# A change to a kernel

A Trainium2 kernel in Tile. Each change is traced through the code before it is run; then its result is given, and at the end why.

## The inputs

From the reference program:

~~~python
D_MODEL = 2048
BATCH = 1
SEQ = 512
DEPTH = 2
N_META = 16
CHUNK = 128
SUB = 16
EPS = 1e-6
RET_HEADS = 8
RET_DK = 128
RET_DV = 256
RET_QK = RET_HEADS * RET_DK
RET_W = RET_HEADS * RET_DV
ROPE_BASE = 10000.0
S5_W = 1024
S5_GH = 16
S5_G = S5_W // S5_GH
S5_P = 64
DT_MIN = 1e-3
DT_MAX = 1e-1
GLA_HEADS = 4
GLA_DK = 256
GLA_DV = 512
GLA_QK = GLA_HEADS * GLA_DK
GLA_W = GLA_HEADS * GLA_DV
GLA_RANK = 16
GLA_TAU = 16.0
IN_AB = 2 * RET_QK + 2 * RET_W + 2 * S5_W
OUT_AB = RET_W + S5_W
IN_C = 2 * GLA_QK + 2 * GLA_W + GLA_RANK
N_EVEN = (DEPTH + 1) // 2
N_ODD = DEPTH // 2
kernel_name = "hybrid_retention_s5_gla_meta"
_drawn_inputs = setup_inputs
def setup_inputs(seed: int = 0) -> dict:
    key = jax.random.key(seed)
    ks = jax.random.split(key, 24)
    f32 = jnp.float32
    def nrm(k, shape, scale):
        return jax.random.normal(k, shape, f32) * scale
    return {
        "x": nrm(ks[0], (BATCH, SEQ, D_MODEL), 1.0),
        "meta": nrm(ks[1], (N_META, D_MODEL), 1.0),
        "norm_ab_w": 1.0 + nrm(ks[2], (N_EVEN, D_MODEL), 0.02),
        "w_in_ab": nrm(ks[3], (N_EVEN, D_MODEL, IN_AB), D_MODEL ** -0.5),
        "ret_norm_w": 1.0 + nrm(ks[4], (N_EVEN, RET_W), 0.02),
        "s5_lam_re": -0.5 + nrm(ks[5], (N_EVEN, S5_G, S5_P), 0.01),
        "s5_lam_im": math.pi * jnp.arange(S5_P, dtype=f32) + nrm(ks[6], (N_EVEN, S5_G, S5_P), 0.01),
        "s5_log_dt": jax.random.uniform(ks[7], (N_EVEN, S5_G), f32, math.log(DT_MIN), math.log(DT_MAX)),
        "s5_b_re": nrm(ks[8], (N_EVEN, S5_G, S5_P, S5_GH), (2 * S5_GH) ** -0.5),
        "s5_b_im": nrm(ks[9], (N_EVEN, S5_G, S5_P, S5_GH), (2 * S5_GH) ** -0.5),
        "s5_c_re": nrm(ks[10], (N_EVEN, S5_G, S5_GH, S5_P), S5_P ** -0.5),
        "s5_c_im": nrm(ks[11], (N_EVEN, S5_G, S5_GH, S5_P), S5_P ** -0.5),
        "s5_d": nrm(ks[12], (N_EVEN, S5_W), 1.0),
        "s5_w_glu": nrm(ks[13], (N_EVEN, S5_W, S5_W), S5_W ** -0.5),
        "w_out_ab": nrm(ks[14], (N_EVEN, OUT_AB, D_MODEL), OUT_AB ** -0.5),
        "norm_c_w": 1.0 + nrm(ks[15], (N_ODD, D_MODEL), 0.02),
        "w_in_c": nrm(ks[16], (N_ODD, D_MODEL, IN_C), D_MODEL ** -0.5),
        "gla_w_gate": nrm(ks[17], (N_ODD, GLA_RANK, GLA_QK), GLA_RANK ** -0.5),
        "gla_b_gate": nrm(ks[18], (N_ODD, GLA_QK), 0.1),
        "gla_norm_w": 1.0 + nrm(ks[19], (N_ODD, GLA_W), 0.02),
        "w_out_c": nrm(ks[20], (N_ODD, GLA_W, D_MODEL), GLA_W ** -0.5),
        "final_norm_w": 1.0 + nrm(ks[21], (D_MODEL,), 0.02),
    }
def setup_inputs(seed=0):
    import zlib
    import numpy as np
    out = dict(_drawn_inputs(seed))
    spreads = {}
    factors = {'ret_norm_w': 5.05,
     's5_lam_re': 64.0,
     's5_lam_im': 38.4,
     's5_log_dt': 38.736,
     's5_b_re': 54.208,
     's5_b_im': 53.624,
     's5_c_re': 54.256,
     's5_c_im': 54.384,
     'norm_c_w': 2.833,
     'gla_b_gate': 2.754,
     'gla_norm_w': 18.443,
     'final_norm_w': 7.649}
    for name, (base, spread) in spreads.items():
        noise = np.random.default_rng([zlib.crc32(name.encode()), seed]).standard_normal(out[name].shape)
        drawn = base * np.exp(spread * noise) if base else spread * noise
        out[name] = __import__('jax').numpy.asarray(drawn.astype(out[name].dtype))
    for name, factor in factors.items():
        out[name] = (out[name] * factor).astype(out[name].dtype)
    return out
~~~

## The kernel

This version passes the check below. Parts that the changes do not touch are left out, as marked.

~~~python
import math
from contextlib import ExitStack
import numpy as np
import concourse.bass as bass
import concourse.tile as tile
from concourse import mybir
from concourse._compat import with_exitstack
F32 = mybir.dt.float32
F32R = mybir.dt.float32r
I32 = mybir.dt.int32
AF = mybir.ActivationFunctionType
ALU = mybir.AluOpType
AX = mybir.AxisListType
PSUM = bass.MemoryType.PSUM
DRAM = bass.MemoryType.DRAM
P = 128
D = 2048
KT = D // P
META = 16
SEQ = 512
L = META + SEQ
HALF = L // 2
NCH = SEQ // P
EPS = 1e-6
RH, RDK, RDV = 8, 128, 256
GH, GDK, GDV = 4, 256, 512
NG, GC, NP = 64, 16, 64
T = 8
NC8 = L // T
NPAIR = NG // 2
C_Q, C_K, C_V, C_ZA, C_U, C_ZB = 0, 1024, 2048, 4096, 6144, 7168
D_Q, D_K, D_V, D_Z, D_G = 0, 1024, 2048, 4096, 6144
GR = 16
MAGIC = 12582912.0
# ... lines 35 to 65 left out
def tile_hybrid(ctx: ExitStack, tc: tile.TileContext, d: dict, out: bass.AP, dbg=None):
    nc = tc.nc
    V, A, PE, G = nc.vector, nc.scalar, nc.tensor, nc.gpsimd
    dma = nc.sync.dma_start
    dmab = nc.gpsimd.dma_start
    es = ctx.enter_context
    cpool = es(tc.tile_pool(name="cpool", bufs=1, side="left"))
    wpool = es(tc.tile_pool(name="wpool", bufs=3, side="left"))
    xpool = es(tc.tile_pool(name="xpool", bufs=1, side="left"))
    dpool = es(tc.tile_pool(name="dpool", bufs=1, space=DRAM))
    psm = es(tc.tile_pool(name="psm", bufs=2, space=PSUM))
    psx = es(tc.tile_pool(name="psx", bufs=4, space=PSUM))
    def mx(name):
        return psx.tile([P, 512], F32, name=name, tag="mx")
    def tap(key, src, row0=None, n=None):
        if dbg is not None and key in dbg:
            dst = dbg[key]
            dma(dst if row0 is None else dst[row0:row0 + n], src)
    cst = cpool.tile([P, P + GC], F32, name="cst")
    ident = cst[:, :P]
    hmask = cst[:, P:P + GC]
    NV = 64
    voff = {}
    wv0 = cpool.tile([P, KT], F32, name="wv0")
    wv = cpool.tile([P, NV], F32, name="wv")
    def vec(nm, k):
        if nm == "norm_ab_w":
            return wv0[:, k:k + 1]
        return wv[:, voff[nm] + k:voff[nm] + k + 1]
    rb = cpool.tile([P, L], F32, name="rb")
    zcol = cpool.tile([P, 1], F32, name="zcol")
    V.memset(zcol, 0.0)
    def rsqrt(pool, ms, shape, np_, tag):
        v = pool.tile(shape, F32, name="rs_v", tag=tag + "v")
        V.tensor_scalar(v[:np_], ms, EPS, None, op0=ALU.add)
        y = pool.tile(shape, F32, name="rs_y", tag=tag + "y", bufs=2)
        V.tensor_scalar(y.bitcast(I32)[:np_], v.bitcast(I32)[:np_], -0.5, 1597463007.0, op0=ALU.mult, op1=ALU.add)
        for _ in range(3):
            t = pool.tile(shape, F32, name="rs_t", tag=tag + "t")
            V.scalar_tensor_tensor(t[:np_], y[:np_], -0.5, y[:np_], op0=ALU.mult, op1=ALU.mult)
            V.tensor_tensor(t[:np_], t[:np_], v[:np_], op=ALU.mult)
            y2 = pool.tile(shape, F32, name="rs_y", tag=tag + "y", bufs=2)
            V.scalar_tensor_tensor(y2[:np_], t[:np_], 1.5, y[:np_], op0=ALU.add, op1=ALU.mult)
            y = y2
        return y
    WPRI = 3000
    def panel_steps(res, wsrc, row0, col, xs, tok0=0, x0=None, wpri=1):
        nk = len(xs)
        x0 = tok0 if x0 is None else x0
        at = psm.tile([P, 2, 512], F32, name="acc", tag="mm")
        if tok0 == 0:
            acc = at[:, :, :HALF]
            runs = [(acc[:, hf, :], slice(x0 + hf * HALF, x0 + (hf + 1) * HALF)) for hf in range(2)]
        else:
            acc = halves(at[:, 0, :])
            runs = [(at[:, 0, :], slice(x0, x0 + SEQ))]
        CK = 4
        def load(kc):
            with tc.high_priority(offset=wpri * WPRI):
                wr = wpool.tile([P, CK, P], F32, name="wr")
                r = row0 + kc * CK * P
                dma(wr, wsrc[r:r + CK * P, col:col + P].rearrange("(k p) m -> p k m", p=P))
            with tc.high_priority(offset=WPRI):
                wh = wpool.tile([P, CK, P], F32R, name="wh")
                wl = wpool.tile([P, CK, P], F32R, name="wl")
                A.copy(wh, wr)
                V.tensor_tensor(wl, wr, wh.bitcast(F32), op=ALU.subtract)
            return wh, wl
        for kc in range(nk // CK):
            wh, wl = load(kc)
            pace[:] = [wh]
            for k in range(CK):
                kk = kc * CK + k
                xh, xl = xs[kk]
                for pi, (a, b) in enumerate(((wh, xh), (wh, xl), (wl, xh))):
                    for o, cols in runs:
                        PE.matmul(o, a[:, k, :], b[:, cols],
                                  start=(kk == 0 and pi == 0), stop=(kk == nk - 1 and pi == 2))
            yield
        res.append(acc)
    def panel(*a, **kw):
        res = []
        for _ in panel_steps(res, *a, **kw):
            side_step()
        return res[0]
    side, pace = [], []
    def side_step():
        if side:
            w_ = side.pop(0)
            if w_ is not None:
                w_()
    def paced(t, eng=None):
        src = pace[0].bitcast(F32)[:, 0, :1]
        if eng is None:
            A.copy(t[:, :1], src)
        else:
            eng.tensor_copy(t[:, :1], src)
    def both(*fs):
        def run():
            for f_ in fs:
                f_()
        return run
    def early():
        return tc.high_priority(offset=WPRI)
    def halves(ap):
        return ap.rearrange("p (a b) -> p a b", a=2)
    xha = xpool.tile([P, KT, L], F32R, name="xha")
    xla = xpool.tile([P, KT, L], F32R, name="xla")
    xhl = [(xha[:, k, :], xla[:, k, :]) for k in range(KT)]
    xT_d = dpool.tile([KT, P, L], F32, name="xT_d")
    r0a_cm = tc.tile_pool(name="r0a", bufs=1, side="right")
    r0a = r0a_cm.__enter__()
    cst0 = r0a.tile([P, 2 * L + 4 * RH + P], F32, name="cst0")
# ... lines 179 to 182 left out
    p0_cm = tc.tile_pool(name="p0", bufs=1, side="left")
    p0 = p0_cm.__enter__()
    vrow0 = p0.tile([KT, P], F32, name="vrow0")
    A.dma_start(vrow0, d["norm_ab_w"].rearrange("o (k p) -> (o k) p", p=P))
    vrows = p0.tile([NV, P], F32, name="vrows")
# ... lines 188 to 190 left out
    for nm, n in vec_src:
        src = d[nm]
        if len(src.shape) == 2:
            src = src.rearrange("o n -> (o n)")
        dmab(vrows[r0:r0 + n], src.rearrange("(k p) -> k p", p=P))
        voff[nm] = r0
        r0 += n
    xt = [p0.tile([P, D], F32, name="xt", tag="xt", bufs=NCH) for t in range(NCH)]
    xm = p0.tile([META, D], F32, name="xm")
    XH = D // 2
    xcol = [slice(q * XH, (q + 1) * XH) for q in range(2)]
    for q in range(2):
        with tc.high_priority(offset=(20, 10)[q] * WPRI):
            if q == 0:
                dma(cst, d["cst"])
            for t in range(NCH):
                dma(xt[t][:, xcol[q]], d["x"][0, t * P:(t + 1) * P, xcol[q]])
            dma(xm[:, xcol[q]], d["meta"][:, xcol[q]])
    dma(cst0, d["cst0"])
    pv = mx("pv")
    PE.transpose(pv[:, :KT], vrow0, ident[:KT, :KT])
    V.tensor_copy(wv0, pv[:, :KT])
    ssq = cpool.tile([P, 2, NCH + 1], F32, name="ssq")
    V.memset(ssq, 1.0)
    def squares(t, q, eng):
        src, n = (xt[t], P) if t < NCH else (xm, META)
        junk = p0.tile([P, XH], F32, name="junk", tag="junk", bufs=3)
        o, i, acc = junk[:n], src[:, xcol[q]], ssq[:n, q, t:t + 1]
        if eng is V:
            V.scalar_tensor_tensor(o, i, 1.0, i, op0=ALU.mult, op1=ALU.mult, accum_out=acc)
        else:
            A.activation(o, i, AF.Square, accum_out=acc)
    def turn(k):
        pt = mx("pt")
        for t in range(NCH):
            PE.transpose(pt[:, t * P:(t + 1) * P], xt[t][:, k * P:(k + 1) * P], ident)
        xh, xl = (x[:, META:] for x in xhl[k])
        w_ = vec("norm_ab_w", k)
        A.activation(xh, pt, AF.Copy, scale=w_)
        V.scalar_tensor_tensor(xl, pt, w_, xh.bitcast(F32), op0=ALU.mult, op1=ALU.subtract)
        raw = p0.tile([P, SEQ], F32, name="raw", tag="raw", bufs=6)
        V.tensor_copy(raw, pt) if k % 2 else A.copy(raw, pt)
        dmab(xT_d[k, :, META:], raw)
    def turn_meta(q):
# ... lines 235 to 240 left out
        xm_w = p0.tile([P, KT // 2, META], F32, name="xm_w", tag="xm_w", bufs=2)
        V.tensor_tensor(xm_w, ptv, wv0[:, ks].unsqueeze(2).to_broadcast([P, KT // 2, META]), op=ALU.mult)
        A.copy(xha[:, ks, :META], xm_w)
        V.tensor_tensor(xla[:, ks, :META], xm_w, xha[:, ks, :META].bitcast(F32), op=ALU.subtract)
        raw = p0.tile([P, KT // 2, META], F32, name="rawm", tag="rawm", bufs=2)
        A.copy(raw, ptv)
        dmab(xT_d[ks, :, :META].rearrange("k p c -> p k c"), raw)
    w_in = d["w_in_ab"][0]
    w_out = d["w_out_ab"][0]
    u_acc = [], []
    first = [panel_steps(u_acc[j], w_in, 0, C_U + j * P, xhl, wpri=15) for j in range(2)]
    def first_steps(n):
        for _ in range(n):
            for g in first:
                next(g)
# ... lines 256 to 275 left out
    V.tensor_copy(wv, pv[:, :NV])
    V.tensor_tensor(ssq[:, 0], ssq[:, 0], ssq[:, 1], op=ALU.add)
    V.tensor_scalar(ssq[:, 0], ssq[:, 0], 1.0 / D, None, op0=ALU.mult)
    rs = rsqrt(cpool, ssq[:, 0], [P, NCH + 1], P, "rs0")
    rsb = p0.tile([P, NCH + 1, P], F32, name="rsb")
    V.tensor_copy(rsb, rs.unsqueeze(2).to_broadcast([P, NCH + 1, P]))
    pr, prm = mx("pr0"), mx("pr1")
    for c in range(NCH):
# ... lines 284 to 288 left out
    hpool = es(tc.tile_pool(name="hpool", bufs=1, side="left"))
    H = hpool.tile([P, KT, L], F32, name="H")
    h = [H[:, k, :] for k in range(KT)]
    hsmall = es(tc.tile_pool(name="hsmall", bufs=1, side="left"))
    rbh = halves(rb)
    V.tensor_tensor(ropc, ropc, rb, op=ALU.mult)
    V.tensor_tensor(rops, rops, rb, op=ALU.mult)
    u_d = dpool.tile([NG * GC, T, NC8], F32, name="u_d")
    k_d = dpool.tile([8, P, 8, T * GC], F32, name="k_d")
    y_d = dpool.tile([8, P, 8, NC8], F32, name="y_d")
    ca_d = dpool.tile([8, 2, NP, 2, 4, T * GC], F32, name="ca_d")
    x_d = dpool.tile([8, 2, NP, 2, 4, NC8], F32, name="x_d")
    yg_d = dpool.tile([8, P, L], F32, name="yg_d")
    uu_d = dpool.tile([8, P, 8, NC8], F32, name="uu_d")
    U = H[:, :KT // 2, :].rearrange("p k l -> p (k l)").rearrange("p (g c) -> p g c", c=NC8)
    St = H[:, KT // 2:, :].rearrange("p k l -> p (k l)").rearrange("p (j r c) -> p j r c", j=2, c=NC8)
    def u_out(m, acc):
        ut = r0a.tile([P, T, NC8], F32, name="ut", tag="vf", bufs=3)
# ... lines 307 to 320 left out
    u_out(1, u_acc[1][0])
    u_out(2, panel(w_in, 0, C_U + 2 * P, xhl))
    sb_cm = tc.tile_pool(name="sb", bufs=1, side="left")
    sb = sb_cm.__enter__()
    af = sb.tile([P, 4, NPAIR], F32, name="af")
    pw = sb.tile([P, T + 1, 2, NPAIR], F32, name="pw")
    NLV = 2
    A2 = [cpool.tile([P, 2, 2, NPAIR], F32, name=f"A2_{v}") for v in range(NLV)]
    bb = [sb.tile([P, NPAIR, GC], F32, name=f"bb{j}") for j in range(2)]
    CT = [sb.tile([P, NPAIR, GC], F32, name=f"CT{j}") for j in range(2)]
    NQ = 32
    cnt = [0]
    def sm(shape=None, dt=F32):
        cnt[0] += 1
        return sd.tile(shape or [NQ, P], dt, name="z", tag="z", bufs=12)
    sd_cm = tc.tile_pool(name="sd", bufs=1, side="left")
    sd = sd_cm.__enter__()
    lr = sd.tile([NQ, P], F32, name="lr")
    li = sd.tile([NQ, P], F32, name="li")
    ld = sd.tile([NQ, 2], F32, name="ld")
    dma(lr, d["s5_lam_re"][0].rearrange("(r g) p -> r (g p)", g=2))
    dma(li, d["s5_lam_im"][0].rearrange("(r g) p -> r (g p)", g=2))
    dma(ld, d["s5_log_dt"][0].rearrange("(r g) -> r g", g=2))
    cls_ = []
    for nm in ("s5_c_re", "s5_c_im"):
        for mg in range(2):
            cl = sd.tile([P, 4, 2, NP], F32, name="cl", tag="cl", bufs=4)
            dmab(cl[:, :, 0, :], d[nm][0].rearrange("(m g) h p -> m (g h) p", g=8)[mg * 4:mg * 4 + 4].rearrange("m q p -> q m p"))
            cls_.append(cl)
    def ts(o, i, s1, s2, op0, op1=None):
        if op1 is None:
            V.tensor_scalar(o, i, s1, None, op0=op0)
        else:
            V.tensor_scalar(o, i, s1, s2, op0=op0, op1=op1)
    def tt(o, a, b, op):
        V.tensor_tensor(o, a, b, op=op)
    def stt(o, a, s, b, op0, op1):
        V.scalar_tensor_tensor(o, a, s, b, op0=op0, op1=op1)
    def dexp(o, x, shape):
        xc, n, r, p, n1, n2 = (sm(shape) for _ in range(6))
        ts(xc, x, 89.0, -104.0, ALU.min, ALU.max)
# ... lines 362 to 379 left out
    def v2(ap):
        return ap.rearrange("r (g p) -> r g p", g=2)
    mag, th = sd.tile([NQ, P], F32, name="mag"), sm()
# ... lines 383 to 385 left out
    tr = sd.tile([NQ, P], F32, name="tr")
# ... lines 387 to 394 left out
    sn, hs = sd.tile([NQ, P], F32, name="sn"), sd.tile([NQ, P], F32, name="hs")
    A.activation(sn, tr, AF.Sin)
    A.activation(hs, tr, AF.Sin, scale=0.5)
    abf = sd.tile([NQ, 4, P], F32, name="abf")
    are, aim, fre, fim = (abf[:, j, :] for j in range(4))
# ... lines 400 to 430 left out
    def cmul(dst, a, b, n):
        bb = [b[:, j:j + 1, :].to_broadcast([P, n, NPAIR]) if n > 1 else b[:, j:j + 1, :] for j in range(2)]
        for j in range(2):
            q = sd.tile([P, 4, NPAIR], F32, name="cm", tag="cm", bufs=2)[:, :n]
            tt(q, a[:, :, 1, :], bb[1 - j], ALU.mult)
            tt(dst[:, :, j, :], a[:, :, 0, :], bb[j], ALU.mult)
            tt(dst[:, :, j, :], dst[:, :, j, :], q, ALU.add if j else ALU.subtract)
# ... lines 438 to 441 left out
    for v in range(NLV):
        if v:
            nxt_ = sd.tile([P, 1, 2, NPAIR], F32, name="pT", tag="pT", bufs=2)
# ... lines 445 to 450 left out
    bt = [sd.tile([P, NPAIR, GC], F32, name="bt", tag="tmp", bufs=3) for j in range(2)]
# ... lines 452 to 456 left out
    for j in range(2):
        q = sd.tile([P, NPAIR, GC], F32, name="bq", tag="tmp", bufs=3)
# ... lines 459 to 472 left out
    s1_cm = tc.tile_pool(name="s1", bufs=1, side="left")
    s1 = s1_cm.__enter__()
    def pwv(j, ps_):
        v = pw[:, 0:T, j, ps_][:, ::-1, :]
        return v.rearrange("p n r -> p r n").unsqueeze(3).to_broadcast([P, 4, T, GC])
    PT, p1s = {}, {}
    def state_in(b4, j):
        ps_ = slice(b4 * 4, b4 * 4 + 4)
        o = s1.tile([P, 4, T, GC], F32, name="p1", tag="big", bufs=3)
        q = s1.tile([P, 4 * T * GC], F32, name="p1q", tag="tmp", bufs=1)
        paced(q)
        q = q.rearrange("p (r t h) -> p r t h", r=4, t=T)
        bv = [bb[i][:, ps_, :].unsqueeze(2).to_broadcast([P, 4, T, GC]) for i in range(2)]
        tt(q, bv[1], pwv(1 - j, ps_), ALU.mult)
        tt(o, bv[0], pwv(j, ps_), ALU.mult)
        tt(o, o, q, ALU.add if j else ALU.subtract)
        p1s[b4, j] = o
    def state_turn(b4, j):
        o = p1s.pop((b4, j))
        pp = mx("pp")
        for r in range(4):
            PE.transpose(pp[:, r * P:(r + 1) * P], o[:, r].rearrange("p t h -> p (t h)"), ident)
        w = s1.tile([P, 4, P], F32, name="P1T", tag="P1T", bufs=10)
        A.copy(w, pp.rearrange("p (r q) -> p r q", r=4))
        PT[b4, j] = w
    def state_mm(b4):
        ps_ = slice(b4 * 4, b4 * 4 + 4)
        for j in range(2):
            po = mx("po")
            for r in range(4):
                for g in range(2):
                    PE.matmul(po[g * NP:(g + 1) * NP, r * NC8:(r + 1) * NC8], PT[b4, j][:, r, g * NP:(g + 1) * NP],
                              U[:, (b4 * 4 + r) * 2 + g, :], start=True, stop=True)
            A.copy(St[:, j, ps_, :], po[:, :4 * NC8].rearrange("p (r c) -> p r c", r=4))
    zero = sb.tile([P, T * GC], F32, name="zero")
# ... lines 508 to 510 left out
    bbD = [[sb.tile([P, 4, 2, GC], F32, name=f"bbD{i}{j}") for j in range(2)] for i in range(2)]
# ... lines 512 to 515 left out
    def lag_a(b4, j):
        ps_ = slice(b4 * 4, b4 * 4 + 4)
        o = sb.tile([P, 4, T + 1, GC], F32, name="CA", tag="CA", bufs=4)
        q = sb.tile([P, 4 * (T + 1) * GC], F32, name="CAq", tag="CAq", bufs=1)
# ... lines 520 to 534 left out
    def lag_b(b4):
        ps_ = slice(b4 * 4, b4 * 4 + 4)
        CA = lag_in.pop(b4)
# ... lines 538 to 547 left out
        kt = sb.tile([P, T * GC], F32, name="kt", tag="kt", bufs=1)
# ... lines 549 to 579 left out
    def second_pools():
        nonlocal r0b, r0b_cm, kwm3, stm3, vtm3
        s1_cm.__exit__(None, None, None)
        r0b_cm = tc.tile_pool(name="r0b", bufs=1, side="right")
        r0b = r0b_cm.__enter__()
        kwm3, stm3 = stacked(r0b, "kwm3", P), stacked(r0b, "stm3", META)
        vtm3 = stacked(r0b, "vtm3", RDV)
    def scan_pools():
        nonlocal scp, scp_cm
        sb_cm.__exit__(None, None, None)
        scp_cm = tc.tile_pool(name="scp", bufs=1, side="right")
        scp = scp_cm.__enter__()
    def advance(v, cs_, rr):
        n, np_ = len(range(*cs_.indices(NC8))), rr.stop - rr.start
        prev = St[:, :, rr, cs_.start - 2 ** v:cs_.stop - 2 ** v:cs_.step]
        to = St[:, :, rr, cs_]
        m0, m1 = (A2[v][:, j, :, rr].unsqueeze(3).to_broadcast([P, 2, np_, n]) for j in range(2))
        q1, q2 = (scp.tile([P, 512], F32, name="sc", tag="sc", bufs=2)[:, :2 * np_ * n] for _ in range(2))
        paced(q1)
        q1, q2 = (q.rearrange("p (j r c) -> p j r c", j=2, r=np_) for q in (q1, q2))
        V.tensor_tensor(q1, prev, m0, op=ALU.mult)
        V.tensor_tensor(q2, prev[:, ::-1], m1, op=ALU.mult)
        V.tensor_tensor(q1, q1, to, op=ALU.add)
        V.tensor_tensor(to, q1, q2, op=ALU.add)
    NS = NC8 - 1
    HP = NPAIR // 4
# ... lines 606 to 608 left out
    def h_load(k):
        paced(h[k])
        dma(h[k], xT_d[k])
# ... lines 612 to 616 left out
    def state_out(b4):
        ps_ = slice(b4 * 4, b4 * 4 + 4)
        for j in range(2):
            dmab(x_d[b4, j].rearrange("p g r c -> g p (r c)"), St[:, j, ps_, :].rearrange("p r c -> p (r c)"))
    s5_in = {}
    for b4 in range(8):
        side.append(lambda b4=b4: state_out(b4))
    for k in range(KT // 2, KT):
        side.append(lambda k=k: h_load(k))
    def s5_load(b8):
        b4, rs_ = b8 // 2, slice(b8 % 2 * 2, b8 % 2 * 2 + 2)
        gs = slice(rs_.start * 2, rs_.stop * 2)
        p3 = s2.tile([P, 4, T * GC], F32, name="p3", tag="p3", bufs=2)
        ca = s2.tile([P, 2, 2, T * GC], F32, name="ca", tag="ca", bufs=2)
        uc = s2.tile([P, 4, NC8], F32, name="uc", tag="uc", bufs=2)
        xs = s2.tile([P, 2, 2, NC8], F32, name="xs", tag="xs", bufs=2)
# ... lines 633 to 638 left out
    def s5_out(b8):
        p3, ca, uc, xs = s5_in.pop(b8)
        b4, g0 = b8 // 2, b8 % 2 * 4
        Y = s2.tile([P, 4, NC8], F32, name="Y", tag="Y", bufs=2)
        py = [mx("py0"), mx("py1")]
# ... lines 644 to 658 left out
    def out_proj_panel(wsrc, row0, os, m, tok0=0):
        acc = panel(wsrc, row0, m * P, os, tok0=tok0, x0=0)
        hv = halves(h[m][:, tok0:])
        with early():
            tt(hv, acc, hv, ALU.add)
    def out_proj(wsrc, row0, os, tok0=0, after=None):
        for m in range(KT):
            out_proj_panel(wsrc, row0, os, m, tok0)
            if after is not None:
                after(m)
    def split(pool, src, n, tag, bufs, scale=None):
        oh = pool.tile([P, n], F32R, name="oh", tag=tag + "h", bufs=bufs)
        ol = pool.tile([P, n], F32R, name="ol", tag=tag + "l", bufs=bufs)
        A.copy(oh, src)
        tt(ol, src, oh.bitcast(F32), ALU.subtract)
        return oh, ol
    S0, S1, S2 = (slice(j * 32, j * 32 + META) for j in range(3))
    SK = 64 + META
    def stacked(pool, name, n):
        t = pool.tile([SK, n], F32R, name=name)
        V.tensor_copy(t, zcol[:SK].to_broadcast([SK, n]))
        return t
    def stack_a(t, src, scale=None):
        for rows in (S0, S1):
            if scale is None:
                A.copy(t[rows], src)
            else:
                A.activation(t[rows], src, AF.Copy, scale=scale)
        if scale is None:
            tt(t[S2], src, t.bitcast(F32)[S0], ALU.subtract)
        else:
            stt(t[S2], src, scale, t.bitcast(F32)[S0], ALU.mult, ALU.subtract)
    def stack_b(t, src):
        for rows in (S0, S2):
            A.copy(t[rows], src)
        tt(t[S1], src, t.bitcast(F32)[S0], ALU.subtract)
    NF0, NF1 = 3, 7
    y_in = []
    def s5_gelu(m):
        if m > 0:
            yt = y_in.pop()
            yg = fpool.tile([P, L], F32, name="yg", tag="f", bufs=NF0)
# ... lines 701 to 705 left out
        yt = fpool.tile([P, T, NC8], F32, name="yt", tag="f", bufs=NF0)
# ... lines 707 to 709 left out
    def rope(col):
        acc = panel(w_in, 0, col, xhl)
        q = r0a.tile([P, L], F32, name="q", tag="qk", bufs=4)
        sw = r0a.tile([P, L], F32, name="sw", tag="vf", bufs=3)
        with early():
            A.copy(halves(sw)[0:64], acc[64:128])
            A.copy(halves(sw)[64:128], acc[0:64])
            tt(halves(q), acc, halves(ropc), ALU.mult)
        tt(sw, sw, rops, ALU.mult)
        tt(q, q, sw, ALU.add)
        return q
    def toks(c):
        return slice(META + c * P, META + (c + 1) * P)
    lg = np.log1p(-np.exp2(-5.0 - np.arange(RH)))
    def ret_panels(hd, order="kqvvzz", after=lambda n: None):
        res, sz, nv = {}, [], 0
        for n, what in enumerate(order):
# ... lines 727 to 730 left out
            elif what == "v":
                if nv == 0:
                    vt = r0b.tile([P, NCH, RDV], F32, name="vt", tag="vt", bufs=1)
                fs = slice(nv * P, (nv + 1) * P)
                acc = panel(w_in, 0, C_V + hd * RDV + nv * P, xhl)
                vf = r0a.tile([P, L], F32, name="vf", tag="vf", bufs=3)
# ... lines 737 to 746 left out
            else:
                acc = panel(w_in, 0, C_ZA + hd * RDV + len(sz) * P, xhl)
                z = r0b.tile([P, L], F32, name="sz", tag="sz", bufs=4)
                with early():
# ... lines 751 to 755 left out
    def ret_mix(hd, k_, q_, vt, vtm, sz):
        kw = r0b.tile([P, NCH - 1, P], F32, name="kw", tag="kw", bufs=1)
# ... lines 758 to 760 left out
        PE.transpose(pt[:META, 3 * P:4 * P], k_[:, :META], ident)
        A.activation(kw, pt[:, :3 * P].rearrange("p (c f) -> p c f", c=3), AF.Copy, scale=kdec[:, hd:hd + 1])
        stack_a(kwm3, pt[:META, 3 * P:], kdecm[:META, hd:hd + 1])
        st = r0b.tile([P, NCH, P], F32, name="st", tag="st", bufs=2)
        stm = r0b.tile([META, META], F32, name="stm", tag="stm", bufs=1)
        pt = mx("ps")
        for c in range(NCH):
            PE.matmul(pt[:, c * P:(c + 1) * P], k_[:, toks(c)], q_[:, toks(c)], start=True, stop=True)
        stt(st, pt.rearrange("p (c i) -> p c i", c=NCH), kinv[:, hd:hd + 1],
            causal.unsqueeze(1).to_broadcast([P, NCH, P]), ALU.mult, ALU.mult)
        pt = mx("psm")
# ... lines 772 to 774 left out
        on = r0b.tile([P, NCH, RDV], F32, name="on", tag="on", bufs=1)
        onm = r0b.tile([META, RDV], F32, name="onm", tag="onm", bufs=1)
        sq = r0b.tile([P, NCH + 1], F32, name="sq", tag="sq", bufs=2)
        V.memset(sq[:, NCH:], 0.0)
        po = mx("pom")
        PE.matmul(po[:META, :RDV], stm3, vtm, start=True, stop=True)
        A.activation(onm, po[:META, :RDV], AF.Copy, scale=qdec[:META, hd:hd + 1])
        S = None
        for c in range(NCH):
# ... lines 784 to 788 left out
            S2 = r0b.tile([P, RDV], F32, name="S", tag="S", bufs=2)
# ... lines 790 to 793 left out
            S = S2
            po = mx("po")
            PE.matmul(po[:, :RDV], st[:, c, :], vt[:, c, :], start=True, stop=False)
            PE.matmul(po[:, :RDV], q_[:, toks(c)], S, start=False, stop=True)
            A.activation(on[:, c, :], po[:, :RDV], AF.Copy, scale=qdec[:, hd:hd + 1])
        jk = r0b.tile([P, RDV], F32, name="jk", tag="jk", bufs=1)
        for c in range(NCH):
            A.activation(jk, on[:, c, :], AF.Square, accum_out=sq[:, c:c + 1])
        A.activation(jk[:META], onm, AF.Square, accum_out=sq[:META, NCH:])
        ts(sq, sq, 1.0 / RDV, None, ALU.mult)
        rs = rsqrt(r0b, sq, [P, NCH + 1], P, "rs1")
        for c in range(NCH):
            ts(on[:, c, :], on[:, c, :], rs[:, c:c + 1], None, ALU.mult)
        ts(onm, onm, rs[:META, NCH:], None, ALU.mult)
        return on, onm, sz
    def ret_fin(hd, O, on, onm, sz):
        for j in range(2):
            pt, pm = mx("pot"), mx("pom2")
            for c in range(NCH):
                PE.transpose(pt[:, c * P:(c + 1) * P], on[:, c, j * P:(j + 1) * P], ident)
            PE.transpose(pm[:, :META], onm[:, j * P:(j + 1) * P], ident[:META, :META])
            of = r0a.tile([P, L], F32, name="of", tag="vf", bufs=3)
            w_ = vec("ret_norm_w", hd * 2 + j)
            stt(of[:, META:], pt, w_, sz[j][:, META:], ALU.mult, ALU.mult)
            stt(of[:, :META], pm[:, :META], w_, sz[j][:, :META], ALU.mult, ALU.mult)
            tap("oaT", of, (hd * 2 + j) * P, P)
            O.append(split(opool, of, L, "O", 4))
# ... lines 821 to 824 left out
    opool_cm = tc.tile_pool(name="opool", bufs=1, side="left")
    opool = opool_cm.__enter__()
    O = []
    cur = p_1
    for hd in range(1, RH):
        def before(n):
            if n == 0:
                if hd == 1:
                    ret_fin(0, O, *m_0)
                before.mixed = ret_mix(hd, *cur)
            elif n == 1:
                ret_fin(hd, O, *before.mixed)
        if hd < RH - 1:
            nxt = ret_panels(hd + 1, after=before)
            cur = nxt
            if hd == 1:
# ... lines 841 to 843 left out
                s2_cm = tc.tile_pool(name="s2", bufs=1, side="right")
# ... lines 845 to 850 left out
            elif hd == 3:
# ... lines 852 to 854 left out
                fpool_cm = tc.tile_pool(name="fpool", bufs=1, side="left")
# ... lines 856 to 862 left out
        if hd % 2 == 1 and hd < RH - 1:
            out_proj(w_out, (hd - 1) * RDV, O)
            O = []
    pend = (w_out, (RH - 2) * RDV, O)
    fpool_cm.__exit__(None, None, None)
    r0b_cm.__exit__(None, None, None)
    r0a_cm.__exit__(None, None, None)
    r1p_cm = tc.tile_pool(name="r1p", bufs=1, side="right", reuse_waits="tile")
    r1p = r1p_cm.__enter__()
    fpool_cm = tc.tile_pool(name="fpool2", bufs=1, side="left", reuse_waits="tile")
    fpool = fpool_cm.__enter__()
    yhl = []
    for m in range(8):
        yg = fpool.tile([P, L], F32, name="yg", tag="f", bufs=NF1)
        dma(yg, yg_d[m])
        yhl.append(split(r1p, yg, L, "y", 8))
    def glu(grp):
        res = []
        for m4 in range(4):
            m = grp * 4 + m4
            acc = panel(w_in, 0, C_ZB + m * P, xhl)
            z = fpool.tile([P, L], F32, name="zb", tag="f", bufs=NF1)
            with early():
# ... lines 886 to 888 left out
        for m4 in range(4):
# ... lines 890 to 892 left out
            sg = fpool.tile([P, L], F32, name="sg", tag="f", bufs=NF1)
# ... lines 894 to 903 left out
    O = [split(opool, z, L, "O", 4) for z in ob]
    ob = glu(1)
    out_proj(w_out, RDV * RH, O)
    O = [split(r1p, z, L, "O", 4) for z in ob]
    sqa = hsmall.tile([P, L], F32, name="sqa")
    GM = 32 + GR
    wgc = []
    wr = fpool.tile([P, L], F32, name="wr", tag="f", bufs=NF1)[:, :KT * GR].rearrange("p (k m) -> p k m", k=KT)
    dma(wr, d["w_in_c"][0, :, D_G:D_G + GR].rearrange("(k p) m -> p k m", p=P))
    for q in range(2):
        w = fpool.tile([P, L], F32, name="wgc", tag="f", bufs=NF1).bitcast(F32R)
        w = w[:, :8 * GM].rearrange("p (k m) -> p k m", k=8)
        wq = wr[:, q * 8:(q + 1) * 8, :]
        V.tensor_copy(w[:, :, GR:32], zcol.unsqueeze(2).to_broadcast([P, 8, 32 - GR]))
        A.copy(w[:, :, :GR], wq)
        tt(w[:, :, 32:], wq, w.bitcast(F32)[:, :, :GR], ALU.subtract)
        wgc.append(w)
    def finish(m):
        xh, xl = xhl[m]
        w_ = vec("norm_c_w", m)
        A.activation(xh, h[m], AF.Copy, scale=w_)
        stt(xl, h[m], w_, xh.bitcast(F32), ALU.mult, ALU.subtract)
        if m == 0:
            A.activation(sqa, h[m], AF.Square)
        else:
            s = fpool.tile([P, L], F32, name="s", tag="f", bufs=NF1)
            A.activation(s, h[m], AF.Square)
            (G if m < KT - 2 else V).tensor_tensor(sqa, sqa, s, op=ALU.add)
        tap("h1T", h[m], m * P, P)
    out_proj(w_out, 2048 + 512, O, after=finish)
    r1p_cm.__exit__(None, None, None)
    if dbg is not None and dbg.get("stop") == "l0":
        return
    w_in = d["w_in_c"][0]
    w_out = d["w_out_c"][0]
    glow = stacked(hsmall, "glow", L)
    one = hsmall.tile([P, 1], F32, name="one")
    V.memset(one, 1.0)
    accg = psm.tile([P, 2, 512], F32, name="accg", tag="mm")
    for k in range(KT):
        for xi, x in enumerate(xhl[k]):
            for hf in range(2):
                PE.matmul(accg[:GM, hf, :HALF], wgc[k // 8][:, k % 8, :], x[:, hf * HALF:(hf + 1) * HALF],
                          start=(k + xi == 0), stop=(k == KT - 1 and xi == 1))
    accg = accg[:, :, :HALF]
    fpool_cm.__exit__(None, None, None)
    opool_cm.__exit__(None, None, None)
    pq = mx("pq")
    sq = hsmall.tile([P, NCH + 1], F32, name="sq1")
    V.memset(sq, 0.0)
    for c in range(NCH):
        PE.matmul(pq[:, c:c + 1], sqa[:, toks(c)], one, start=True, stop=True)
    PE.matmul(pq[:META, NCH:NCH + 1], sqa[:, :META], one, start=True, stop=True)
    ts(sq[:, :NCH], pq[:, :NCH], 1.0 / D, None, ALU.mult)
    ts(sq[:META, NCH:], pq[:META, NCH:NCH + 1], 1.0 / D, None, ALU.mult)
    rs = rsqrt(hsmall, sq, [P, NCH + 1], P, "rs2")
    gz_cm = tc.tile_pool(name="gz", bufs=1, side="right", reuse_waits="tile")
    gz = gz_cm.__enter__()
    rsb = gz.tile([P, NCH + 1, P], F32, name="rsb")
    V.tensor_copy(rsb, rs.unsqueeze(2).to_broadcast([P, NCH + 1, P]))
    pr, prm = mx("pr"), mx("prm")
    for c in range(NCH):
        PE.matmul(pr[:, c * P:(c + 1) * P], rsb[:, c, :], ident, start=True, stop=True)
    PE.matmul(prm[:, :META], rsb[:META, NCH, :], ident[:META, :META], start=True, stop=True)
    A.copy(rb[:, META:], pr)
    A.copy(rb[:, :META], prm[:, :META])
    g_ = gz.tile([GR, L], F32, name="g_")
    A.copy(halves(g_), accg[32:32 + GR])
    tt(halves(g_), accg[:GR], halves(g_), ALU.add)
    tt(g_, g_, rb[:GR], ALU.mult)
    stack_b(glow, g_)
    gz_cm.__exit__(None, None, None)
    gp = es(tc.tile_pool(name="gp", bufs=1, side="right", reuse_waits="tile"))
    NL, NT = 7, 7
    cst1 = gp.tile([P, NL * 64 + P], F32, name="cst1")
    dma(cst1, d["cst1"])
    lmask = [cst1[:, j * 64:(j + 1) * 64].bitcast(I32) for j in range(NL)]
    dmask = cst1[:, NL * 64:NL * 64 + P].bitcast(I32)
    def gt(name, tag, bufs, shape=None):
        return gp.tile(shape or [P, L], F32, name=name, tag=tag, bufs=bufs)
    wg, kwm, vtm = stacked(gp, "wg", GDK), stacked(gp, "kwm", GDK), stacked(gp, "vtm", GDV)
    rbm = halves(rb[:, META:])
    w3 = [[] for _ in range(4)]
    wb = []
    def last_weights(f4):
        for k in range(4):
            tag, bufs = (("q", 2), ("S", 2))[k % 2]
            wr = gt("wr", tag, bufs, [P, 512])
            r = (GH - 1) * GDV + k * P
            dma(wr, w_out[r:r + P, f4 * 512:(f4 + 1) * 512])
            wh, wl = (t[:, :512] for t in xhl[f4 * 4 + k])
            A.copy(wh, wr)
            tt(wl, wr, wh.bitcast(F32), ALU.subtract)
            w3[f4].append((wh, wl))
    def last_norm():
        for f4, (tag, bufs) in enumerate((("k", 2), ("k", 2), ("b", 2), ("b", 2))):
            wb.append(gt("wb", tag, bufs))
            dma(wb[f4][:, :512], d["final_norm_w"][f4 * 512:(f4 + 1) * 512].unsqueeze(0).to_broadcast([P, 512]))
    def turn_group(f4):
        pts = []
        for c in range(NCH):
            pt = mx("pf")
            for f in range(4):
                PE.transpose(pt[:, f * P:(f + 1) * P], h[f4 * 4 + f][:, toks(c)], ident)
            pts.append(pt)
        for c in range(NCH):
            if c % 2:
                V.tensor_copy(h[f4 * 4 + c][:, :512], pts[c])
            else:
                A.copy(h[f4 * 4 + c][:, :512], pts[c])
    def evac(parts, src):
        if len(parts) == 1:
            A.copy(parts[0], src)
        else:
            A.copy(parts[0].bitcast(F32R), src)
            tt(parts[1].bitcast(F32R), src, parts[0], ALU.subtract)
    def products(o, pairs):
        todo = []
        for a, b in pairs:
            if len(a) == 1:
                todo.append((a[0], b[0]))
            else:
                (ah, al), (bh, bl) = ([t.bitcast(F32R) for t in x] for x in (a, b))
                todo += [(ah, bh), (ah, bl), (al, bh)]
        for n, (a, b) in enumerate(todo):
            PE.matmul(o, a, b, start=(n == 0), stop=(n == len(todo) - 1))
    def gate(hd, on, zs):
        O = []
        for j in range(4):
            pt = mx("pot")
            for c in range(NCH):
                PE.transpose(pt[:, c * P:(c + 1) * P], on[c][:, j * P:(j + 1) * P], ident)
            of = gt("of", "tmp", NT, [P, SEQ])
            stt(of, pt, vec("gla_norm_w", hd * 4 + j), zs[j], ALU.mult, ALU.mult)
            tap("ogT", of, (hd * 4 + j) * P, P)
            if hd < GH - 1:
                if j == 0:
                    ohl = [gt("o_", tag, 1, [P, NCH, GDV]) for tag in ("Oh", "Ol")]
                oh, ol = (t[:, j, :].bitcast(F32R) for t in ohl)
            else:
                if j == 0:
                    o4 = gt("o4", "vt", 1, [P, NCH, GDV])
                tag, bufs = (("S", 2), ("q", 2))[j // 2]
                oh, ol = o4[:, j, :].bitcast(F32R), gt("o_", tag, bufs, [P, SEQ]).bitcast(F32R)
            A.copy(oh, of)
            tt(ol, of, oh.bitcast(F32), ALU.subtract)
            O.append((oh, ol))
        return O
    def gate_weights(hd):
        wr = gt("wr", "tmp", NT)[:GR, :GDK]
        dma(wr, d["gla_w_gate"][0, :, hd * GDK:(hd + 1) * GDK])
        stack_a(wg, wr)
    done = None
    gate_weights(0)
    for hd in range(GH):
        bs = []
        for j in range(2):
# ... lines 1061 to 1064 left out
            for hf in range(2):
                sl = slice(hf * HALF, (hf + 1) * HALF)
                PE.matmul(px[hf][:, :HALF], wg[:, j * P:(j + 1) * P], glow[:, sl], start=True, stop=True)
                A.activation(e[:, sl], px[hf][:, :HALF], AF.Abs, bias=vec("gla_b_gate", f))
                ts(la[:, sl], px[hf][:, :HALF], vec("gla_b_gate", f), 0.0, ALU.add, ALU.min)
            A.activation(e, e, AF.Exp, scale=-1.0)
            A.activation(e, e, AF.Ln, bias=1.0)
            tt(la, la, e, ALU.subtract)
            b = gt("b", "b", 2)
            for lo, hi in [(0, META)] + [(META + c * P, META + (c + 1) * P) for c in range(NCH)]:
                V.tensor_tensor_scan(b[:, lo:hi], one.to_broadcast([P, hi - lo]), la[:, lo:hi], 0.0,
                                     op0=ALU.mult, op1=ALU.add)
            bs.append((b, la))
        if hd < GH - 1:
            gate_weights(hd + 1)
        ks, qs = [], []
        odd = []
        for j in range(2):
            acc = panel(w_in, 0, D_K + hd * GDK + j * P, xhl)
            k_ = gt("k", "k", 2)
            with early():
                tt(halves(k_), acc, rbh, ALU.mult)
            ks.append(k_)
        for j in range(2):
            acc = panel(w_in, 0, D_Q + hd * GDK + j * P, xhl, tok0=META)
            q_ = gt("q", "q", 2, [P, SEQ])
            with early():
                stt(halves(q_), acc, 1.0 / 16, rbm, ALU.mult, ALU.mult)
            qs.append(q_)
        if done is not None:
            O = gate(*done)
        st = gt("st", "st", 1, [P, SEQ])
        G.memset(st, 0.0)
        pd, p1 = mx("pd"), mx("p1")
        for j in range(2):
            b, la = bs[j]
            qo = gt("qo", "qh", 2, [P, SEQ])[:, :SEQ // 2]
            ev = lambda ap: ap[:, META:].rearrange("p (n two) -> p n two", two=2)[:, :, 1]
            A.activation(qo, ev(la), AF.Exp, scale=1.0 / 16)
            tt(qo, qo, qs[j].rearrange("p (n two) -> p n two", two=2)[:, :, 1], ALU.mult)
            odd.append(qo)
# ... lines 1106 to 1109 left out
        for c in range(NCH):
            for j in range(2):
                for r in (0, 64):
                    PE.matmul(p1[r:r + 64, c * 64:(c + 1) * 64], ks[j][:, META + c * P + r:META + c * P + r + 64],
                              odd[j][:, c * 64:(c + 1) * 64], start=(j == 0), stop=(j == 1))
        stv = st.rearrange("p (c i) -> p c i", c=NCH)
        V.copy_predicated(stv, dmask.unsqueeze(1).to_broadcast([P, NCH, P]), pd.rearrange("p (c i) -> p c i", c=NCH))
        def place(sz, lv, ps):
            nb = 64 // sz
            n = 64 if sz == 64 else P
            o = st[:n].rearrange("p (c b two s) -> p c b two s", c=NCH, two=2, s=sz)[:, :, :, 1, :]
            m_ = lmask[lv][:n].rearrange("p (b s) -> p b s", s=sz).unsqueeze(1).to_broadcast([n, NCH, nb, sz])
            V.copy_predicated(o, m_, ps[:n, :NCH * 64].rearrange("p (c b s) -> p c b s", c=NCH, s=sz))
        place(1, NL - 1, p1)
        for lv, sz in enumerate((64, 32, 16, 8, 4, 2)):
            NBk = SEQ // (2 * sz)
            kh, qh = [], []
            for j in range(2):
# ... lines 1128 to 1130 left out
                ev_ = e.rearrange("p (n two s) -> p n two s", two=2, s=sz)
                tt(ev_[:, :, 0, :], ref, b[:, :, 0, :], ALU.subtract)
                tt(ev_[:, :, 1, :], b[:, :, 1, :], ref, ALU.subtract)
                A.activation(e, e, AF.Exp, scale=1.0 / 16)
                q_ = gt("qh", "qh", 2, [P, SEQ])[:, :SEQ // 2]
                tt(q_.rearrange("p (n s) -> p n s", s=sz), ev_[:, :, 1, :],
# ... lines 1137 to 1146 left out
            place(sz, lv, pl)
        parts = 2 if hd < GH - 1 else 1
        kwt = [gt("kwt", f"kwt{i}", 1, [P, NCH - 1, GDK]) for i in range(parts)]
        decs = []
        NK = META + (NCH - 1) * P
        for j in range(2):
            b = bs[j][0]
            e = gt("E", "tmp", NT)
            tt(e[:, :META], b[:, META - 1:META].to_broadcast([P, META]), b[:, :META], ALU.subtract)
            bc = b[:, META:NK].rearrange("p (c i) -> p c i", i=P)
            tt(e[:, META:NK].rearrange("p (c i) -> p c i", i=P),
               bc[:, :, P - 1].unsqueeze(2).to_broadcast([P, NCH - 1, P]), bc, ALU.subtract)
            A.activation(e[:, :NK], e[:, :NK], AF.Exp, scale=1.0 / 16)
            tt(e[:, :NK], e[:, :NK], ks[j][:, :NK], ALU.mult)
            dec = gt("dec", "dec", 4, [P, NCH - 1])
            A.activation(dec, bc[:, :, P - 1], AF.Exp, scale=1.0 / 16)
            decs.append(dec)
            pt = mx("pkt")
# ... lines 1165 to 1169 left out
            e2 = gt("E", "tmp", NT, [P, SEQ])
            A.activation(e2, b[:, META:], AF.Exp, scale=1.0 / 16)
            tt(qs[j], qs[j], e2, ALU.mult)
        if 0 < hd < GH - 1:
            out_proj(w_out, (hd - 1) * GDV, O, tok0=META)
        vt = [gt("vt", tag, 1, [P, NCH, GDV]) for tag in (("Oh", "Ol") if parts == 2 else ("vt",))]
        for j in range(4):
            acc = panel(w_in, 0, D_V + hd * GDV + j * P, xhl)
            vf = gt("vf", "tmp", NT)
            with early():
# ... lines 1180 to 1187 left out
        for j in range(4):
            acc = panel(w_in, 0, D_Z + hd * GDV + j * P, xhl, tok0=META)
            z = gt("z", "z", 4, [P, SEQ])
            with early():
# ... lines 1192 to 1195 left out
        if parts == 2:
            low = gt("low", "vt", 1, [P, 4, GDV])
            sts = [gt("st_", "qh", 2, [P, SEQ]) for _ in range(2)]
            evac(sts, st)
            qss = [[gt("q_", "k", 2)[:, :SEQ], low[:, j, :]] for j in range(2)]
            for j in range(2):
                evac(qss[j], qs[j])
            Ss = [[gt("S_", "b", 2)[:, :GDV], low[:, 2 + j, :]] for j in range(2)]
        else:
            sts, qss = [st], [[q] for q in qs]
        S = []
        for j in range(2):
            pkv = mx("pkv")
            PE.matmul(pkv, kwm[:, j * P:(j + 1) * P], vtm, start=True, stop=True)
            s_ = gt("S", "S", 2, [P, GDV])
            A.copy(s_, pkv)
            S.append(s_)
        if parts == 1:
            Ss = [[s_] for s_ in S]
        sq = gt("sq", "sq", 2, [P, NCH])
        on = []
        for c in range(NCH):
            cs_ = slice(c * P, (c + 1) * P)
            if c > 0:
                for j in range(2):
                    pkv = mx("pkv")
                    products(pkv, [([t[:, c - 1, j * P:(j + 1) * P] for t in kwt], [t[:, c - 1, :] for t in vt])])
                    stt(S[j], S[j], decs[j][:, c - 1:c], pkv, ALU.mult, ALU.add)
            if parts == 2:
                for j in range(2):
                    evac(Ss[j], S[j])
            po = mx("po")
            products(po, [([t[:, cs_] for t in sts], [t[:, c, :] for t in vt])] +
                     [([t[:, cs_] for t in qss[j]], Ss[j]) for j in range(2)])
            o = gt("on", "tmp", NT, [P, GDV])
            A.copy(o, po)
            jk = gt("jk", "tmp", NT, [P, GDV])
            A.activation(jk, o, AF.Square, accum_out=sq[:, c:c + 1])
            on.append(o)
        ts(sq, sq, 1.0 / GDV, None, ALU.mult)
        rs = rsqrt(gp, sq, [P, NCH], P, "rs3")
        for c in range(NCH):
            ts(on[c], on[c], rs[:, c:c + 1], None, ALU.mult)
        done = hd, on, zs
    for m in range(KT):
        out_proj_panel(w_out, (GH - 2) * GDV, O, m, tok0=META)
        if m in (0, 2, 4, 6):
            last_weights(m // 2)
        elif m == 8:
            last_norm()
        if m in (5, 9, 13):
            turn_group(m // 4 - 1)
        if m == 11:
            outstage = gate(*done)
    ssq = gt("ssq", "ssq", 1, [P, NCH, 4])
    turn_group(3)
    for c in range(NCH):
        cs_ = slice(c * P, (c + 1) * P)
        hw = []
        for f4 in range(4):
            acc = mx("last")
            for k in range(4):
                (oh, ol), (wh, wl) = outstage[k], w3[f4][k]
                for pi, (a, b) in enumerate(((oh, wh), (ol, wh), (oh, wl))):
                    PE.matmul(acc, a[:, cs_], b, start=(k == 0 and pi == 0), stop=(k == 3 and pi == 2))
            ht = h[f4 * 4 + c][:, :512]
            tt(ht, acc, ht, ALU.add)
            jk = gt("jk", "st", 1, [P, 512])
            A.activation(jk, ht, AF.Square, accum_out=ssq[:, c, f4:f4 + 1])
            o = gt("hw", "tmp", NT, [P, 512])
            tt(o, ht, wb[f4][:, :512], ALU.mult)
            hw.append(o)
        sq = gt("sqf", "sqf", 2, [P, 1])
        V.tensor_reduce(sq, ssq[:, c, :], op=ALU.add, axis=AX.X)
        ts(sq, sq, 1.0 / D, None, ALU.mult)
        rs = rsqrt(gp, sq, [P, 1], P, "rs4")
        for f4, o in enumerate(hw):
            if f4 % 2:
                A.activation(o, o, AF.Copy, scale=rs)
            else:
                ts(o, o, rs, None, ALU.mult)
            dma(out[0, cs_, f4 * 512:(f4 + 1) * 512], o)
_INS = ["x", "meta", "norm_ab_w", "w_in_ab", "ret_norm_w", "s5_lam_re", "s5_lam_im", "s5_log_dt",
        "s5_b_re", "s5_b_im", "s5_c_re", "s5_c_im", "s5_d", "s5_w_glu", "w_out_ab",
        "norm_c_w", "w_in_c", "gla_w_gate", "gla_b_gate", "gla_norm_w", "w_out_c", "final_norm_w"]
def kernel(**inputs):
    import concourse.bacc as _bacc
    from concourse.bass_utils import run_bass_kernel_spmd as _run
    nc = _bacc.Bacc("TRN2", target_bir_lowering=False, num_devices=1)
    arrays, args = {}, {}
    data = {name: np.ascontiguousarray(inputs[name]) for name in _INS}
    data.update(host_tables())
    for name, a in data.items():
        arrays[f"in_{name}_dram"] = a
        args[name] = nc.dram_tensor(f"in_{name}_dram", a.shape, mybir.dt.from_np(a.dtype), kind="ExternalInput").ap()
    out = nc.dram_tensor("out_dram", (1, SEQ, D), F32, kind="ExternalOutput").ap()
    with tile.TileContext(nc) as tc:
        tile_hybrid(tc, args, out)
    r = _run(nc, [arrays], core_ids=[0])
    return r.results[0]["out_dram"]
~~~

## The check

Each version is built for the chip and then run in the instruction-level simulator with its race detector on. The run must end, and the outputs must be finite and agree with the reference within bounds. A version can fail by a data race, a semaphore race, a deadlock, NaN or inf, wrong values, a read of memory that it has not written, or a refusal by the build. The simulator fills memory that was never written with NaN and refuses most reads of bytes that still belong to an earlier tile. Tile gives a tile its slot at its first write; tiles of one tag take their slots in the order in which the code first writes them, while other ready work may be reordered; a deadlock over slots is found when the kernel is built. The race detector takes semaphore waits and drains, with what follows from them, as order. Queue order serves between TensorE's matmuls and transposes, except in the row-tile case below; on another engine it does not order a compute instruction's write after an earlier compute instruction's read, whatever the distance. It also counts as data races, when nothing orders them, two engines on one PSUM bank and 32-partition quadrant, reads included; two matmuls from different row tiles of one tiling mode into one bank and quadrant; and two Pool instructions in which different Q7 cores both read or both write the same 16 partitions, the cores being counted from each operand's start partition. A wait on an engine's compute instruction covers its earlier compute instructions. Most reads of SBUF or PSUM bytes last written under another tensor's name are refused, padding included.

## Change 1, to the kernel above

~~~diff
--- before.py
+++ after.py
@@ -95,9 +95,9 @@
     rb = cpool.tile([P, L], F32, name="rb")
     zcol = cpool.tile([P, 1], F32, name="zcol")
     V.memset(zcol, 0.0)
-    def rsqrt(pool, ms, shape, np_, tag):
+    def rsqrt(pool, ms, shape, np_, tag, scale=1.0):
         v = pool.tile(shape, F32, name="rs_v", tag=tag + "v")
-        V.tensor_scalar(v[:np_], ms, EPS, None, op0=ALU.add)
+        V.tensor_scalar(v[:np_], ms, scale, EPS, op0=ALU.mult, op1=ALU.add)
         y = pool.tile(shape, F32, name="rs_y", tag=tag + "y", bufs=2)
         V.tensor_scalar(y.bitcast(I32)[:np_], v.bitcast(I32)[:np_], -0.5, 1597463007.0, op0=ALU.mult, op1=ALU.add)
         for _ in range(3):
@@ -985,16 +985,15 @@
     rbm = halves(rb[:, META:])
     w3 = [[] for _ in range(4)]
     wb = []
-    def last_weights(f4):
-        for k in range(4):
-            tag, bufs = (("q", 2), ("S", 2))[k % 2]
-            wr = gt("wr", tag, bufs, [P, 512])
-            r = (GH - 1) * GDV + k * P
-            dma(wr, w_out[r:r + P, f4 * 512:(f4 + 1) * 512])
-            wh, wl = (t[:, :512] for t in xhl[f4 * 4 + k])
-            A.copy(wh, wr)
-            tt(wl, wr, wh.bitcast(F32), ALU.subtract)
-            w3[f4].append((wh, wl))
+    def last_weights(f4, k):
+        tag, bufs = (("q", 2), ("S", 2))[k % 2]
+        wr = gt("wr", tag, bufs, [P, 512])
+        r = (GH - 1) * GDV + k * P
+        dma(wr, w_out[r:r + P, f4 * 512:(f4 + 1) * 512])
+        wh, wl = (t[:, :512] for t in xhl[f4 * 4 + k])
+        A.copy(wh, wr)
+        tt(wl, wr, wh.bitcast(F32), ALU.subtract)
+        w3[f4].append((wh, wl))
     def last_norm():
         for f4, (tag, bufs) in enumerate((("k", 2), ("k", 2), ("b", 2), ("b", 2))):
             wb.append(gt("wb", tag, bufs))
@@ -1239,15 +1238,18 @@
         done = hd, on, zs
     for m in range(KT):
         out_proj_panel(w_out, (GH - 2) * GDV, O, m, tok0=META)
-        if m in (0, 2, 4, 6):
-            last_weights(m // 2)
-        elif m == 8:
+        for n in ((2 * m, 2 * m + 1) if m < 5 else (m + 5,)):
+            if n < 16:
+                last_weights(n // 4, n % 4)
+        if m == 8:
             last_norm()
         if m in (5, 9, 13):
             turn_group(m // 4 - 1)
         if m == 11:
             outstage = gate(*done)
     ssq = gt("ssq", "ssq", 1, [P, NCH, 4])
+    def stt2(o, i, acc):
+        V.scalar_tensor_tensor(o, i, 1.0, i, op0=ALU.mult, op1=ALU.mult, accum_out=acc)
     turn_group(3)
     for c in range(NCH):
         cs_ = slice(c * P, (c + 1) * P)
@@ -1260,21 +1262,25 @@
                     PE.matmul(acc, a[:, cs_], b, start=(k == 0 and pi == 0), stop=(k == 3 and pi == 2))
             ht = h[f4 * 4 + c][:, :512]
             tt(ht, acc, ht, ALU.add)
-            jk = gt("jk", "st", 1, [P, 512])
-            A.activation(jk, ht, AF.Square, accum_out=ssq[:, c, f4:f4 + 1])
             o = gt("hw", "tmp", NT, [P, 512])
-            tt(o, ht, wb[f4][:, :512], ALU.mult)
+            if c == NCH - 1 and f4 == 3:
+                jk = gt("jk", "z", 4, [P, 512])
+                stt2(jk, ht, ssq[:, c, f4:f4 + 1])
+                tt(o, ht, wb[f4][:, :512], ALU.mult)
+            else:
+                jk = gt("jk", "st", 1, [P, 512])
+                A.activation(jk, ht, AF.Square, accum_out=ssq[:, c, f4:f4 + 1])
+                tt(o, ht, wb[f4][:, :512], ALU.mult)
             hw.append(o)
         sq = gt("sqf", "sqf", 2, [P, 1])
         V.tensor_reduce(sq, ssq[:, c, :], op=ALU.add, axis=AX.X)
-        ts(sq, sq, 1.0 / D, None, ALU.mult)
-        rs = rsqrt(gp, sq, [P, 1], P, "rs4")
+        rs = rsqrt(gp, sq, [P, 1], P, "rs4", scale=1.0 / D)
         for f4, o in enumerate(hw):
             if f4 % 2:
                 A.activation(o, o, AF.Copy, scale=rs)
             else:
                 ts(o, o, rs, None, ALU.mult)
-            dma(out[0, cs_, f4 * 512:(f4 + 1) * 512], o)
+            (A.dma_start if f4 % 2 and c == NCH - 1 else dma)(out[0, cs_, f4 * 512:(f4 + 1) * 512], o)
 _INS = ["x", "meta", "norm_ab_w", "w_in_ab", "ret_norm_w", "s5_lam_re", "s5_lam_im", "s5_log_dt",
         "s5_b_re", "s5_b_im", "s5_c_re", "s5_c_im", "s5_d", "s5_w_glu", "w_out_ab",
         "norm_c_w", "w_in_c", "gla_w_gate", "gla_b_gate", "gla_norm_w", "w_out_c", "final_norm_w"]
~~~

### Trace

1. The hunks, in order.
 - `rsqrt` gains `scale=1.0`, and its first VectorE op becomes multiply-then-add on tag `tag + "v"`.
 - `last_weights(f4)` becomes `last_weights(f4, k)`, one piece per call. It touches tags `"q"` (2) and `"S"` (2), the `xhl` tiles and the lists `w3`.
 - The last projection loop calls it for piece numbers `n` on a new timetable, and `last_norm` moves from `elif` to its own `if`.
 - `stt2` is new. On the last trip (c=3, f4=3) the sum of squares goes to VectorE, with scratch in tag `"z"` (4) instead of `"st"` (1).
 - The separate `ts(sq, sq, 1.0 / D, ...)` goes, folded into `rsqrt(..., scale=1.0 / D)`.
 - Output DMAs for c=3 and f4=1,3 are issued from `A.dma_start`.

2. `rsqrt` arithmetic. The callers for rs0, rs1, rs2 and rs3 pass five positional arguments, so `scale` is 1.0 and `v = ms*1.0 + EPS`, the same number as `ms + EPS`. For rs4 the value was `(sq*(1/D)) + EPS` in two ops and is now the same formula in one. Two immediates on `V.tensor_scalar` already appear two lines lower (`-0.5, 1597463007.0`), with an fp32 SBUF input and output. `sq` is written by `V.tensor_reduce` before it is read. The operands are legal and the value is kept.

3. Which pieces run when? With `m < 5` the pair is `(2m, 2m+1)`: m=0 gives 0,1; m=1 gives 2,3; m=2 gives 4,5; m=4 gives 8,9. From m=5 it is `m + 5`: m=5 gives 10, m=8 gives 13, m=10 gives 15, m=11 gives 16. `if n < 16` drops 16 and the later ones up to 20. Each of 0..15 occurs once and ascending, so `w3[n // 4]` receives k=0,1,2,3 in order, which is how the final loop indexes `w3[f4][k]`.

4. Could a late piece collide with `gate(*done)` over slots? For hd=3, gate takes `(("S", 2), ("q", 2))[j // 2]` for `ol`: j=0,1 hold both S slots and j=2,3 both q slots, until the final matmuls read `outstage`. A `wr` written after that would wait for those matmuls, which themselves wait for `w3`: a cycle. The last piece, n=15, is at m=10, and `outstage = gate(*done)` is at m == 11. Every `wr` therefore precedes gate's tiles in its tag's order, so that cycle cannot form.

5. Slots inside the new timetable. Even k uses q, odd k uses S, with two slots each. Piece 0 waits for an older q tile (`qs` of head 3), read by the head's products before this loop; S likewise holds `S[j]` of head 3, last read by `po`. Piece 4 reuses the slot of piece 0, whose readers are `A.copy(wh, wr)` and the `tt` for `wl`, neither waiting for any later piece. Each reuse waits only on earlier work.

6. Are the `xhl` destinations still in use when overwritten? The last readers are head 3's `panel(..., xhl)` calls for V and Z. The loop's panels use `O`, that is, the `Oh`/`Ol` tiles of head 2. Tile orders the overwrite after those reads. The final loop reads only `[:, :512]`, written in full by the copy and the subtraction. Delaying the writes can only put them later, and they still precede their readers in the code.

7. The other calls in the loop. `last_norm` ran at m=8 by `elif` and runs at m=8 by `if`; it takes tags k and b, which no piece uses. `turn_group(0)` at m=5 touches h[0..3], finished by the panels m=0..3; no piece touches `h`. The new loop variable `n` is a local of `tile_hybrid`. The printed helpers called later (`gate`, `products`, `turn_group`) either bind their own `n` or use none, so nothing is captured wrongly.

8. Tag z for the scratch. Its four slots hold `zs` of head 3, each `[P, SEQ]`, and the new tile is `[P, 512]`: the same 2048 bytes per partition, no growth. `zs` is last read by the `stt` in gate at m=11, code order before the final loop. One slot is needed, once. Its content is never read, and the op writes all 512 columns.

9. Does `stt2` give the same sum, given that gp's `ssq` is never memset? The instruction has the form of the V branch of `squares`: `V.scalar_tensor_tensor(o, i, 1.0, i, ..., accum_out=acc)`. The Trainium skill, on VectorE instructions with no wait between them, describes an accumulator output as a second instruction that reads the accumulator out to its destination with no inputs. The column is thus overwritten, not added to. Columns f4=0..2 for c=3 come from ScalarE, column 3 from VectorE; `ssq[:, 3, :]` is full before `V.tensor_reduce`. Whether `squares` is called with V is in lines left out.

10. Hazards of that op. Both tensor inputs are the same `ht`, starting in one quadrant, so the mixed-quadrant hang condition is absent; `jk` is a separate tile. The following `tensor_reduce` reads the accumulator on the same engine. The Trainium skill's VectorE page warns that the pipeline drain does not make such a read safe without a semaphore. Both accesses are tile operands, `accum_out` included, so Tile records that dependency and places the wait.

11. Final stores. Odd f4 tiles are scaled by `A.activation(o, o, AF.Copy, scale=rs)` and then stored by `A.dma_start`. Issue order on ACT alone would not cover the write's completion, but the tile dependency gives the DMA its wait. The four column ranges `f4 * 512` are disjoint, so stores from two queues never share bytes. A plain fp32 store without cast or transpose suits HWDGE; the skill's DMA page lists ACT as such an issuer. The tmp slots are filled in the same order as before, and c=3 is the last trip, so nothing waits on these beyond the closing drain.

12. Weighing. No fault was found. The riskiest new access is the late piece 15 on tag S beside gate's long-held `ol` tiles; `if n < 16` with m=10 before `if m == 11` closes it. The residual doubt is the VectorE accumulation form, whose use elsewhere is partly in unseen lines. The forecast is that the build completes and the outputs match.

Verdict before the run: it passes the check (chance of passing: 92 in 100).

### Result

The version passed the check.

## Why change 1 passed

A near version deadlocked:

~~~text
DeadlockException: Deadlock detected!
Tile wr_23239 (needed by I-23240, InstDMACopy from kernel.py::992) is waiting for a slot of tag 'q' of pool 'gp' (bufs=2); all of that tag's slots are held by o__23206, o__23216.
If the tiles on a line above must be live at the same time, raise bufs= for their tag or give some of them another tag.
  line 1298, in kernel: with tile.TileContext(nc) as tc:
~~~

From that version to this one:

~~~diff
--- before.py
+++ after.py
@@ -1239,5 +1239,5 @@
     for m in range(KT):
         out_proj_panel(w_out, (GH - 2) * GDV, O, m, tok0=META)
-        for n in ((2 * m, 2 * m + 1) if m < 2 else (m + 2,)):
+        for n in ((2 * m, 2 * m + 1) if m < 5 else (m + 5,)):
             if n < 16:
                 last_weights(n // 4, n % 4)
~~~

The easiest place to break is the slot order of tags `q` and `S`. `outstage = gate(*done)` at m=11 gives its `ol` tiles both `S` slots (j=0,1) and both `q` slots (j=2,3). They stay live until the last projection's matmuls, which also need every `w3[f4][k]`. A `wr` first written after gate therefore waits on readers that wait on it.

The line that prevents this is `for n in ((2 * m, 2 * m + 1) if m < 5 else (m + 5,))`. Pieces 0 to 9 go out by m=4, and piece 15 at m=10, before gate.

The near version's `m < 2 else (m + 2,)` puts piece 13 at m=11 ahead of gate, but piece 14 at m=12 and piece 15 at m=13. Piece 14 has k=2, hence tag `q`. The message agrees: `wr_23239` waits for tag 'q' of 'gp' (bufs=2), held by `o__23206` and `o__23216`, the names gate gives its `ol` tiles. The deciding rule, slots taken at first write in code order, comes from the check's description; the message confirms it. That deadlock is found while building, so no program reaches a chip.

The trace in hindsight. The forecast was right. Step 4 decided it: it asked about exactly this cycle and closed it with piece 15 at m=10 against gate at m=11. The recount agrees: m=5 gives 10, m=10 gives 15, m=11 gives 16, which is dropped. Two details slip, and the verdict rests on neither. Step 2 gives the line it cites an fp32 input and output, but that line reads and writes its tiles through `bitcast(I32)`. Step 7 lists `products` among the helpers called later, but its calls all come before this loop.

Step 9's claim that the column is overwritten, "not added to", is an inference from the accumulator read described in the skill. The call of `squares` with V lies in lines left out. The pass settles that doubt for the simulator only, and likewise the ACT-issued stores and the borrowed `z` slot. A run of this version on a chip is not run.

To carry over. When allocations are spread over a loop that also calls a helper taking all slots of the same tags for long-lived tiles, compute the trip of the last allocation of each tag. It must come before that helper if the long-lived tiles' readers need what it loads.
